# A change to a kernel

A Trainium2 kernel in Tile. Each change is traced through the code before it is run; then its result is given, and at the end why.

## The inputs

From the reference program:

~~~python
D_MODEL = 2048
BATCH = 1
SEQ = 1024
DEPTH = 2
GRID_W = 64
CTX_LEN = 256
HEAD_DIM = 128
HALF_DIM = HEAD_DIM // 2
AXIS_FREQS = HEAD_DIM // 4
ROPE_THETA = 10000.0
N_HEADS_A = 8
N_KV_A = 2
N_HEADS_B = 8
N_KV_B = 2
G_A = N_HEADS_A // N_KV_A
G_B = N_HEADS_B // N_KV_B
Q_BLOCK = 128
WINDOW = 128
BAND = Q_BLOCK + 2 * WINDOW
ATTN_SCALE = HEAD_DIM ** -0.5
NEG_INF = -1e30
Q_W = (N_HEADS_A + N_HEADS_B) * HEAD_DIM
KV_A_W = N_KV_A * HEAD_DIM
KV_B_W = N_KV_B * HEAD_DIM
KV_W = 2 * KV_A_W + 2 * KV_B_W
ATTN_WIDTH = Q_W
EVEN_IN = Q_W + KV_W + ATTN_WIDTH
POOL_WIDTH = D_MODEL
POOL_SIZES = (2, 4, 8, 16)
N_POOL_GROUPS = len(POOL_SIZES)
POOL_GROUP = POOL_WIDTH // N_POOL_GROUPS
ODD_IN = 2 * POOL_WIDTH
EPS = 1e-6
N_EVEN = (DEPTH + 1) // 2
N_ODD = DEPTH // 2
kernel_name = 'hybrid_dit_gqa_window_pool_prefix'
_drawn_inputs = setup_inputs
def setup_inputs(seed: int = 0) -> dict:
    key = jax.random.key(seed)
    ks = jax.random.split(key, 24)
    f32 = jnp.float32
    def nrm(k, shape, s):
        return jax.random.normal(k, shape, f32) * s
    return {
        'x': nrm(ks[0], (BATCH, SEQ, D_MODEL), 1.0),
        'c': nrm(ks[1], (BATCH, D_MODEL), 1.0),
        'ctx': nrm(ks[2], (BATCH, CTX_LEN, D_MODEL), 1.0),
        'c_ctx': nrm(ks[3], (D_MODEL,), 1.0),
        'ev_mod_w': nrm(ks[4], (N_EVEN, D_MODEL, 3 * D_MODEL), 0.5 * D_MODEL ** -0.5),
        'ev_mod_b': nrm(ks[5], (N_EVEN, 3 * D_MODEL), 0.02),
        'ev_pre_g': 1.0 + nrm(ks[6], (N_EVEN, D_MODEL), 0.05),
        'ev_post_g': 1.0 + nrm(ks[7], (N_EVEN, D_MODEL), 0.05),
        'ev_w_in': nrm(ks[8], (N_EVEN, D_MODEL, EVEN_IN), D_MODEL ** -0.5),
        'ev_q_norm': 1.0 + nrm(ks[9], (N_EVEN, HEAD_DIM), 0.05),
        'ev_k_norm': 1.0 + nrm(ks[10], (N_EVEN, HEAD_DIM), 0.05),
        'ev_sink': nrm(ks[11], (N_EVEN, N_HEADS_B), 0.5),
        'ev_w_out': nrm(ks[12], (N_EVEN, ATTN_WIDTH, D_MODEL), ATTN_WIDTH ** -0.5),
        'od_mod_w': nrm(ks[13], (N_ODD, D_MODEL, 3 * D_MODEL), 0.5 * D_MODEL ** -0.5),
        'od_mod_b': nrm(ks[14], (N_ODD, 3 * D_MODEL), 0.02),
        'od_pre_g': 1.0 + nrm(ks[15], (N_ODD, D_MODEL), 0.05),
        'od_post_g': 1.0 + nrm(ks[16], (N_ODD, D_MODEL), 0.05),
        'od_w_in': nrm(ks[17], (N_ODD, D_MODEL, ODD_IN), D_MODEL ** -0.5),
        'od_pool_w': nrm(ks[18], (N_ODD, N_POOL_GROUPS, POOL_GROUP, POOL_GROUP), POOL_GROUP ** -0.5),
        'od_pool_scale': 1.0 + nrm(ks[19], (N_ODD, POOL_WIDTH), 0.1),
        'od_w_out': nrm(ks[20], (N_ODD, POOL_WIDTH, D_MODEL), POOL_WIDTH ** -0.5),
    }
def setup_inputs(seed=0):
    import zlib
    import numpy as np
    out = dict(_drawn_inputs(seed))
    spreads = {}
    factors = {'ev_pre_g': 3.188,
     'ev_post_g': 3.586,
     'ev_q_norm': 8.0,
     'ev_k_norm': 8.0,
     'ev_sink': 64.0,
     'od_mod_b': 2.739,
     'od_pre_g': 2.758,
     'od_post_g': 3.972}
    for name, (base, spread) in spreads.items():
        noise = np.random.default_rng([zlib.crc32(name.encode()), seed]).standard_normal(out[name].shape)
        drawn = base * np.exp(spread * noise) if base else spread * noise
        out[name] = __import__('jax').numpy.asarray(drawn.astype(out[name].dtype))
    for name, factor in factors.items():
        out[name] = (out[name] * factor).astype(out[name].dtype)
    return out
~~~

## The kernel

This version passes the check below. Parts that the changes do not touch are left out, as marked.

~~~python
from contextlib import ExitStack
import numpy as np
import concourse.bass as bass
import concourse.tile as tile
from concourse import mybir
from concourse._compat import with_exitstack
F32 = mybir.dt.float32
F32R = mybir.dt.float32r
AF = mybir.ActivationFunctionType
ALU = mybir.AluOpType
AX = mybir.AxisListType
PSUM = bass.MemoryType.PSUM
P = 128
D = 2048
L = 1024
C = 256
KC = D // P
NH = 2
HL = L // NH
HD = 128
GRID_W = 64
EPS = 1e-6
SC = float(HD) ** -0.5
# ... lines 24 to 30 stand in the diff
    inv = np.float32(10000.0) ** (-np.arange(32, dtype=np.float32) / np.float32(32))
    ang = np.concatenate([row[:, None] * inv, col[:, None] * inv], axis=-1)
    cos, sin = np.cos(ang).T, np.sin(ang).T
    rope = np.stack([np.concatenate([cos, cos]), np.concatenate([sin, -sin])], axis=1)
    i, j = np.arange(P)[:, None], np.arange(P)[None, :]
    before, after, free = np.where(j >= i, 0.0, NEG), np.where(j <= i, 0.0, NEG), np.zeros((P, P))
    band = np.concatenate([before, free, free, free, before, free, after, free, free], axis=1)
    t = np.arange(L)
    edge = np.zeros((P, 4, 16))
    for g, w in enumerate(POOLS):
        n = np.clip(t + w // 2, 0, L) - np.clip(t - w // 2, 0, L)
        edge[:, g, :8] = w / n[:8]
        edge[:, g, 8:] = w / n[-8:]
    f = np.float32
    return {
        "ident": np.eye(P, dtype=f),
# ... lines 47 to 51 left out
def tile_backbone(ctx, tc, ins, out):
    nc = tc.nc
    x, ctx_in = ins["x"][0], ins["ctx"][0]
    const = ctx.enter_context(tc.tile_pool(name="const", bufs=1))
    def pool(stack, name, bufs=1, space=None, side=None):
        kw = {} if space is None else {"space": space}
        if side:
            kw["side"] = side
        return stack.enter_context(tc.tile_pool(name=name, bufs=bufs, reuse_waits="tile", **kw))
    def dram(shape, name):
        return tc.dram_tile(shape, F32, name=name)
    def f32(ap):
        return ap.bitcast(F32)
    load = nc.sync.dma_start
    store = nc.scalar.dma_start
    ident = const.tile([P, P], F32, name="ident")
    load(ident, ins["ident"])
    ones = const.tile([P, P], F32, name="ones")
# ... lines 70 to 72 left out
    pick = const.tile([P, 3], F32, name="pick")
# ... lines 74 to 79 left out
    sink = const.tile([P, 8], F32, name="sink")
    s0 = const.tile([P, KC, 2], F32, name="s0")
    b0 = const.tile([P, KC, 2], F32, name="b0")
# ... lines 83 to 87 left out
    EV_PRE, EV_B = v1[:, 32:48], v1[:, 48:80]
    OD_PRE, PSCALE, OD_B = v2[:, 0:16], v2[:, 16:32], v2[:, 32:64]
    QG, KG = v2[:, 64:65], v2[:, 65:66]
    hcd = [dram([P, 4, 2, C], f"hcd{j}") for j in range(4)]
    kd = [dram([P, 2, L + C], f"kd{j}") for j in range(4)]
    vd = [dram([P, 2, 10, P], f"vd{j}") for j in range(4)]
    qd = [[dram([P, 4, 4, 2, P], f"qd{g}_{n}") for n in range(NH)] for g in range(4)]
    zd = [[dram([P, 4, 4, P], f"zd{g}_{n}") for n in range(NH)] for g in range(4)]
    yd = [[dram([P, 4, 2, HL], f"yd{g}_{n}") for n in range(NH)] for g in range(4)]
    gpd = [[dram([1, 512], f"gpd{i}_{j}") for j in range(4)] for i in range(2)]
    x1d = [dram([P, D], f"x1d{t}") for t in range(8)]
    sd = [dram([P, HL], f"sd{m}") for m in range(4)]
    y1d = [[dram([P, 4, 2, HL], f"y1d{g}_{n}") for n in range(NH)] for g in range(4)]
    def split(dst_h, dst_l, src, hi="act", lo=None):
        if hi == "act":
            nc.scalar.copy(dst_h, src)
        else:
            nc.gpsimd.tensor_scalar(dst_h, src, 1.0, 1.0, op0=ALU.mult, op1=ALU.mult)
        (lo or nc.vector).tensor_tensor(dst_l, src, f32(dst_h), op=ALU.subtract)
    wp = pool(ctx, "w")
    def w_tiles(w, cols, kc=KC, hi="act"):
        nk = 1
        while 2 * nk * cols <= 1024 and 2 * nk <= kc:
            nk *= 2
        sub = max(1, WT // cols)
        for k0 in range(0, kc, nk):
            raw = wp.tile([P, 1024], F32, tag="wr", name="wr", bufs=2)
            raw = raw[:, : nk * cols]
            load(raw.rearrange("p (k m) -> p k m", k=nk), w[k0 * P : (k0 + nk) * P, :].rearrange("(k p) m -> p k m", p=P))
            for s in range(0, nk, sub):
                h = wp.tile([P, WT], F32R, tag="wh", name="wh", bufs=WB)[:, : sub * cols]
                l = wp.tile([P, WT], F32R, tag="wl", name="wl", bufs=WB)[:, : sub * cols]
# ... lines 120 to 129 stand in the diff
                            start=(k == 0 and i == 0), stop=(k == kc - 1 and i == 2),
                        )
    def newton(r, v, tp, n, tag):
        t = tp.tile([P, n], F32, tag=tag, name=tag, bufs=2)
        nc.scalar.activation(r, v, AF.Sqrt)
        nc.vector.reciprocal(r, r)
        nc.vector.tensor_tensor(t, r, r, op=ALU.mult)
        nc.vector.tensor_tensor(t, t, v, op=ALU.mult)
        nc.vector.tensor_scalar(t, t, -0.5, 1.5, op0=ALU.mult, op1=ALU.add)
        nc.vector.tensor_tensor(r, r, t, op=ALU.mult)
    def rstd_rows(r, ss, tp, n, tag):
        v = tp.tile([P, n], F32, tag=tag + "v", name=tag + "v", bufs=2)
        nc.vector.tensor_scalar(v, ss, 1.0 / D, EPS, op0=ALU.mult, op1=ALU.add)
        newton(r, v, tp, n, tag)
    with ExitStack() as st:
        actx = pool(st, "actx", 16)
        psg = pool(st, "psg0", 6, PSUM)
        psm = pool(st, "psm0", 2, PSUM)
        def mtile(name):
            return psm.tile([P, HL], F32, tag="m", name=name)
        s_p0 = st.enter_context(ExitStack())
        p0 = pool(s_p0, "p0", side="right")
        def columns(dst, parts):
            n = sum(k for _, k in parts)
            r = p0.tile([P, P], F32, tag="vr", name="vr")
            at = 0
            for ap, k in parts:
                load(r[at : at + k, :], ap.rearrange("(r p) -> r p", p=P))
                at += k
            t = mtile("vt")
# ... lines 160 to 165 left out
        with ExitStack() as s2:
            xp = pool(s2, "xp", 8)
            ssx = p0.tile([P, 8], F32, name="ssx")
            rx = p0.tile([P, 8], F32, name="rx")
            xt = []
            for t in range(8):
                a = xp.tile([P, D], F32, tag="x", name="x")
                load(a, x[t * P : (t + 1) * P, :])
                j = p0.tile([P, D], mybir.dt.bfloat16, tag="junk", name="junk")
                nc.scalar.activation(j, a, AF.Square, accum_out=ssx[:, t : t + 1])
                rstd_rows(rx[:, t : t + 1], ssx[:, t : t + 1], p0, 1, "nx")
                nc.vector.tensor_scalar(a, a, rx[:, t : t + 1], None, op0=ALU.mult)
                xt.append(a)
            xT = [actx.tile([P, NH, HL], F32, tag="a", name="xT") for _ in range(KC)]
            for n in range(NH):
                for k in range(KC):
                    t = mtile("tx")
                    for tb in range(4):
                        nc.tensor.transpose(t[:, tb * P : (tb + 1) * P], xt[4 * n + tb][:, k * P : (k + 1) * P], ident)
                    if k % 2:
                        nc.vector.tensor_copy(xT[k][:, n], t)
                    else:
                        nc.scalar.copy(xT[k][:, n], t)
        s_h = st.enter_context(ExitStack())
        acth = pool(s_h, "acth", 16)
        columns(v2, [
            (ins["od_pre_g"][0], 16), (ins["od_pool_scale"][0], 16), (ins["od_mod_b"][0][: 2 * D], 32),
            (ins["ev_q_norm"][0], 1), (ins["ev_k_norm"][0], 1),
        ])
        sink_r = p0.tile([1, 8], F32, name="sink_r")
        load(sink_r, ins["ev_sink"])
# ... lines 197 to 206 stand in the diff
                    for kk in range(2):
                        k, w = 2 * q + kk, raw[:, kk, :]
                        if k in on_pe:
                            nc.tensor.matmul(o[:2, :], lhsT=csil[:, k, :], rhs=w, start=k == on_pe[0], stop=False)
                        elif k == 0:
                            nc.vector.tensor_scalar(ac, w, csil[:, k, 0:1], None, op0=ALU.mult)
# ... lines 213 to 235 stand in the diff
                ws = []
                for n in range(NH):
                    w = p0.tile([P, HL], F32, tag="nw", name="nw", bufs=2)
                    nc.scalar.activation(w, xT[k][:, n], AF.Identity, bias=b0[:, k, 0:1], scale=s0[:, k, 0:1])
                    ws.append(w)
                hT[k] = [(acth if k < 8 else actx).tile([P, 2, HL], F32R, tag="a", name="h") for _ in range(NH)]
                for n in range(NH):
                    split(hT[k][n][:, 0], hT[k][n][:, 1], ws[n], "pool")
        w_in = ins["ev_w_in"][0]
        def project(c0, nm):
            outs = {(m, n): psg.tile([P, HL], F32, tag="g", name="g") for m in range(nm) for n in range(NH)}
            gemm(outs, w_tiles(w_in[:, c0 * P : (c0 + nm) * P], nm * P), lambda n, k, t: hT[k][n][:, t])
            return outs
        first = {(m, n): psg.tile([P, HL], F32, tag="g", name="g") for m in range(3) for n in range(NH)}
        tiles = w_tiles(w_in[:, : 3 * P], 3 * P)
        def first_part(j):
# ... lines 252 to 287 stand in the diff
        rope = ev.tile([P, 2, L], F32, name="rope_t")
        load(rope, ins["rope"])
        def etile(tag, bufs=1, dt=F32, shape=None):
            return ev.tile(shape or [P, HL], dt, tag=tag, name=tag, bufs=bufs)
        def rotated(src, n, g=None):
            a, t, r = etile("ra"), etile("rt"), etile("rr")
            cs, sn = (rope[:, i, n * HL : (n + 1) * HL] for i in range(2))
            for o, lo, i in ((a, 0, P), (t, 64, 0), (t, 0, 64)):
                if o is a:
                    os_, is_, tb = o, src, cs
                else:
                    os_, is_, tb = o[i : i + 64, :], src[lo : lo + 64, :], sn[lo : lo + 64, :]
                if g is None:
                    nc.vector.tensor_tensor(os_, is_, tb, op=ALU.mult)
                else:
                    gg = g if o is a else g[lo : lo + 64, :]
                    nc.vector.scalar_tensor_tensor(os_, is_, gg, tb, op0=ALU.mult, op1=ALU.mult)
            nc.gpsimd.tensor_tensor(r, a, t, op=ALU.add)
            return r
        def k_out(src, j, c0, w):
            o = etile("hl", 2, F32R, [P, 2, HL])
            split(o[:, 0, :w], o[:, 1, :w], src, lo=nc.gpsimd)
            store(kd[j][:, :, c0 : c0 + w], f32(o[:, :, :w]))
        def k_norm(g, w):
            sq = etile("sq")
            nc.scalar.activation(sq[:, :w], g[:, :w], AF.Square)
            ss = mtile("ks")
            nc.tensor.matmul(ss[:, :w], lhsT=ones, rhs=sq[:, :w], start=True, stop=True)
            r = etile("kr")
            nc.scalar.activation(r[:, :w], ss[:, :w], AF.Sqrt, bias=eps, scale=1.0 / HD)
            nc.vector.reciprocal(r[:, :w], r[:, :w])
            kn = etile("kn")
            nc.vector.scalar_tensor_tensor(kn[:, :w], g[:, :w], KG, r[:, :w], op0=ALU.mult, op1=ALU.mult)
            return kn
        def v_out(g, j, kb0, w):
            vt = etile("kn")
            nc.scalar.copy(vt[:, :w], g[:, :w])
            t = mtile("tv")
            for i in range(w // P):
                nc.tensor.transpose(t[:, i * P : (i + 1) * P], vt[:, i * P : (i + 1) * P], ident)
            o = etile("hl", 2, F32R, [P, 2, HL])
            nc.scalar.copy(o[:, 0, :w], t[:, :w])
# ... lines 330 to 335 stand in the diff
            for q in range(8):
                raw = etile("mraw", 2, F32, [P, 2, 512])
                load(raw, ins[layer + "_mod_w"][0][q * 256 : (q + 1) * 256, base : base + 512].rearrange("(k p) m -> p k m", p=P))
                for kk in range(2):
                    k = 2 * q + kk
                    if k == 0:
                        nc.vector.tensor_scalar(a, raw[:, kk, :], csil[:, k, 0:1], None, op0=ALU.mult)
                    else:
                        nc.vector.scalar_tensor_tensor(a, raw[:, kk, :], csil[:, k, 0:1], a, op0=ALU.mult, op1=ALU.add)
            o = mtile("mr")
            ks = slice(4 * j, 4 * j + 4)
            if kind == 2:
                r = etile("row", 1, F32, [1, 2, HL])
                load(r[:, 0], ins[layer + "_mod_b"][0:1, base : base + 512])
                load(r[:, 1], ins[layer + "_post_g"][0:1, j * 512 : (j + 1) * 512])
                nc.tensor.matmul(o[:1, :], lhsT=ones[:, 0:1], rhs=a, start=True, stop=True)
                nc.vector.tensor_tensor(r[:, 0], o[:1, :], r[:, 0], op=ALU.add)
                nc.vector.tensor_tensor(r[:, 0], r[:, 0], r[:, 1], op=ALU.mult)
                store(gpd[0 if layer == "ev" else 1][j], r[:, 0])
                return
            for i in range(4):
                nc.tensor.matmul(o[:, i : i + 1], lhsT=a[:, i * P : (i + 1) * P], rhs=ones[:, 0:1], start=True, stop=True)
            if kind == 0:
                nc.vector.tensor_tensor(b1[:, ks], o[:, :4], OD_B[:, ks], op=ALU.add)
            else:
                nc.vector.tensor_tensor(s1[:, ks], o[:, :4], OD_B[:, 16 + 4 * j : 20 + 4 * j], op=ALU.add)
                nc.vector.scalar_tensor_tensor(s1[:, ks], s1[:, ks], 1.0, OD_PRE[:, ks], op0=ALU.add, op1=ALU.mult)
        rest = [("ev", 2, j) for j in range(4)] + [("od", kind, j) for kind in range(3) for j in range(4)]
        def q_out(g, h, n):
            if h < 8:
                sq = etile("sq")
                nc.scalar.activation(sq, g, AF.Square)
                t = mtile("qs")
                for i in range(4):
                    nc.tensor.matmul(t[:, i : i + 1], lhsT=sq[:, i * P : (i + 1) * P], rhs=ones[:, 0:1], start=True, stop=True)
                nc.vector.tensor_copy(rq[:, h * 8 + n * 4 : h * 8 + n * 4 + 4], t[:, :4])
            r = rotated(g, n, QG if h < 8 else None)
            o = etile("hl", 2, F32R, [P, 2, HL])
            split(o[:, 0], o[:, 1], r, lo=nc.gpsimd)
            for t in range(2):
                store(qd[h // 4][n][:, :, h % 4, t, :], f32(o[:, t]).rearrange("p (b d) -> p b d", d=P))
        for (m, n), g in first.items():
            q_out(g, m, n)
# ... lines 379 to 384 stand in the diff
        nc.vector.tensor_scalar(nscq, scq, -SC, None, op0=ALU.mult)
        nc.vector.tensor_scalar(scq, scq, SC, None, op0=ALU.mult)
        kv = [("k", 0), ("v", 0), ("k", 2), ("v", 2)]
        for i, (kind, j0) in enumerate(kv):
            for (m, n), g in project(16 + 2 * i, 2).items():
                j = j0 + m
                if kind == "v":
                    v_out(g, j, 4 * n, HL)
                elif j < 2:
                    k_out(rotated(k_norm(g, HL), n), j, n * HL, HL)
                else:
                    k_out(rotated(g, n), j, n * HL, HL)
            mod_rest(*rest.pop(0))
        for m0 in range(0, 16, 2):
            for (m, n), g in project(24 + m0, 2).items():
                zt = etile("zt", 2)
                nc.scalar.activation(zt, g, AF.Silu)
                store(zd[(m0 + m) // 4][n][:, :, (m0 + m) % 4, :], zt.rearrange("p (b d) -> p b d", d=P))
# ... lines 403 to 405 left out
        hcp = pool(st, "hcp")
        hc = []
        for j in range(4):
            h = hcp.tile([P, 4, 2, C], F32R, name=f"hc{j}")
            load(f32(h), hcd[j])
            hc.append(h)
        for i, (kind, j0) in enumerate(kv):
            outs = {(m, 0): psg.tile([P, HL], F32, tag="g", name="gc")[:, :C] for m in range(2)}
            gemm(outs, w_tiles(w_in[:, (16 + 2 * i) * P : (18 + 2 * i) * P], 2 * P), lambda n, k, t: hc[k // 4][:, k % 4, t])
            for (m, _), g in outs.items():
                j = j0 + m
                if kind == "v":
                    v_out(g, j, 8, C)
                elif j < 2:
                    k_out(k_norm(g, C)[:, :C], j, L, C)
                else:
                    kn = etile("kn")
                    nc.scalar.copy(kn[:, :C], g)
                    k_out(kn[:, :C], j, L, C)
    s_act = ctx.enter_context(ExitStack())
    acta = pool(s_act, "acta", 16)
    def y_tiles(p, d, n):
        ys = []
        for k in range(KC):
            t = p.tile([P, 2, HL], F32R, tag="a", name="y")
            load(f32(t), d[k // 4][n][:, k % 4])
            ys.append(t)
        return ys
# ... lines 434 to 439 stand in the diff
        pso = pool(st, "pso", 1, PSUM)
        band = ap.tile([P, 9 * P], F32, name="band", bufs=1)
# ... lines 442 to 451 stand in the diff
                if dense:
                    pt = ap.tile([P, L + C], F32, tag="pa", name="pa", bufs=5)
                    if h % 2 == 0:
                        cs = psc.tile([P, 2, C], F32, tag="c", name="c")
                        for hh in range(2):
                            for i, (a, b) in enumerate(PASSES):
                                nc.tensor.matmul(cs[:, hh], lhsT=qt[:, h + hh, a], rhs=kt[:, b, L:], start=i == 0, stop=i == 2)
                    for i, (a, b) in enumerate(PASSES):
                        for c2 in range(2):
                            sl = slice(c2 * 512, (c2 + 1) * 512)
                            nc.tensor.matmul(s[:, sl], lhsT=qt[:, h, a], rhs=kt[:, b, sl], start=i == 0, stop=i == 2)
                    idx = (g * 4 + h) * 8 + n
                    nc.vector.reduce_max(l[:, 0:1], s, axis=AX.X)
# ... lines 465 to 472 stand in the diff
                    nb = (b_hi - b_lo) * P
                    used, hh = nb + C, (g - 2) * 4 + h
                    for i, (a, b) in enumerate(PASSES):
                        nc.tensor.matmul(s[:, 512 - nb : 512], lhsT=qt[:, h, a], rhs=kt[:, b, b_lo * P : b_hi * P], start=i == 0, stop=i == 2)
                    for i, (a, b) in enumerate(PASSES):
                        nc.tensor.matmul(s[:, 512 : 512 + C], lhsT=qt[:, h, a], rhs=kt[:, b, L:], start=i == 0, stop=i == 2)
                    m0 = (5 if n == 0 else 0 if n == 7 else 4) * P
                    nc.vector.tensor_tensor_reduce(
# ... lines 481 to 494 stand in the diff
            for i, kb in enumerate(blocks):
                t = pst.tile([P, 4 * P], F32, tag="t", name="t")
                for h in range(4):
# ... lines 498 to 514 stand in the diff
                units += [(pair, n), (pair + 2, n)]
# ... lines 516 to 525 stand in the diff
        for u, (g, n) in enumerate(units):
            cur, ahead = ahead, start(u + 1) if u + 1 < len(units) else None
            values(g, n, kvt[g][1], *cur)
# ... lines 529 to 535 stand in the diff
            gp = ev.tile([P, 512], F32, tag="gp", name="gp", bufs=1)
            load(gp, gps[cg].partition_broadcast(P))
            outs = [psg.tile([P, 512], F32, tag="g", name="g") for _ in range(4)]
            for k0, nk, wt in w_tiles(w[:, cg * 512 : (cg + 1) * 512], 512):
                for t in range(4):
                    for kk in range(nk):
                        k = k0 + kk
                        for i, (a, b) in enumerate(PASSES):
                            nc.tensor.matmul(
                                outs[t], lhsT=y[k][:, a, t * P : (t + 1) * P], rhs=wt[b][:, kk, :],
                                start=(k == 0 and i == 0), stop=(k == KC - 1 and i == 2),
                            )
# ... lines 548 to 557 stand in the diff
                    finish(4 * n + t, og[t], sm[:, 1:2])
        return og
# ... lines 560 to 583 stand in the diff
                    nc.tensor.transpose(t[:, tb * P : (tb + 1) * P], og[tb][k // 4][:, (k % 4) * P : (k % 4 + 1) * P], ident)
                w = ev.tile([P, HL], F32, tag="nw", name="nw", bufs=2)
                nc.scalar.activation(w, t, AF.Identity, bias=b1[:, k : k + 1], scale=s1[:, k : k + 1])
                hT[k][n] = (acta, actb)[n].tile([P, 2, HL], F32R, tag="a", name="h")
                split(hT[k][n][:, 0], hT[k][n][:, 1], w, "pool")
# ... lines 589 to 595 stand in the diff
        u = ev.tile([P, L + 2 * PAD], F32, name="u")
        nc.gpsimd.memset(u[:, :PAD], 0.0)
        nc.gpsimd.memset(u[:, PAD + L :], 0.0)
        def project1(c0, ns=(0, 1)):
            outs = {(m, n): psg.tile([P, HL], F32, tag="g", name="g") for m in range(2) for n in ns}
            gemm(outs, w_tiles(w_in1[:, c0 * P : (c0 + 2) * P], 2 * P), lambda n, k, t: hT[k][n][:, t])
            return outs
        def gate(g):
            zt = ev.tile([P, HL], F32, tag="zt", name="zt", bufs=2)
            nc.scalar.activation(zt, g, AF.Silu)
            return zt
        for m0 in (0, 2):
            for (m, n), g in project1(16 + m0, (0,)).items():
                store(sd[m0 + m], gate(g))
        def pooled(g, outs, m):
            w = POOLS[g]
            for n in range(NH):
                nc.scalar.copy(u[:, PAD + n * HL : PAD + (n + 1) * HL], outs[m, n])
            po = ev.tile([P, 2, L], F32R, tag="po", name="po", bufs=4)
            W = HL + 2 * PAD
            for n in range(NH):
                cur, lo = u[:, n * HL : n * HL + W], 0
                for step in range(g + 1):
                    d = 1 << step
                    nx = ev.tile([P, W], F32, tag=f"s{step % 2}", name="s")
                    eng = nc.gpsimd if step % 2 else nc.vector
                    eng.tensor_tensor(nx[:, lo + d :], cur[:, lo + d :], cur[:, lo : W - d], op=ALU.add)
                    cur, lo = nx, lo + d
                off = PAD + w // 2 - 1
                at = off if n == 0 else off + HL - 8
                nc.vector.tensor_tensor(cur[:, at : at + 8], cur[:, at : at + 8], edge[:, g * 16 + 8 * n : g * 16 + 8 * n + 8], op=ALU.mult)
                cur = cur[:, off : off + HL]
                nc.vector.scalar_tensor_tensor(cur, cur, 1.0 / w, u[:, PAD + n * HL : PAD + (n + 1) * HL], op0=ALU.mult, op1=ALU.subtract)
                sl = slice(n * HL, (n + 1) * HL)
                split(po[:, 0, sl], po[:, 1, sl], cur)
            return po
        for g in range(4):
# ... lines 633 to 636 left out
            for c2 in range(2):
# ... lines 638 to 641 left out
                    gs[m, n] = p
                mx = {(m, n): psg.tile([P, HL], F32, tag="g", name="mx") for m in range(2) for n in range(NH)}
                gemm(mx, w_tiles(ins["od_pool_w"][0][g][:, cc * P : (cc + 2) * P], 2 * P, 4), lambda n, k, t: po[k][:, t, n * HL : (n + 1) * HL], 4)
                for (m, n), p in mx.items():
                    if (m, n) in gs:
                        zt = gate(gs[m, n])
                    else:
                        zt = ev.tile([P, HL], F32, tag="zt", name="zt", bufs=2)
                        load(zt, sd[cc + m])
                    nc.vector.scalar_tensor_tensor(zt, p, PSCALE[:, 4 * g + cc + m : 4 * g + cc + m + 1], zt, op0=ALU.mult, op1=ALU.mult)
                    yt = ev.tile([P, 2, HL], F32R, tag="yt", name="yt")
                    split(yt[:, 0], yt[:, 1], zt)
# ... lines 654 to 670 stand in the diff
]
def kernel(**inputs):
    import concourse.bacc as bacc
    from concourse.bass_utils import run_bass_kernel_spmd
    nc = bacc.Bacc("TRN2", target_bir_lowering=False, num_devices=1)
    arrays, aps = {}, {}
    given = {name: inputs[name] for name in _INS} | _constants()
    for name, a in given.items():
        a = np.ascontiguousarray(a)
        arrays[f"in_{name}_dram"] = a
        aps[name] = nc.dram_tensor(f"in_{name}_dram", a.shape, mybir.dt.from_np(a.dtype), kind="ExternalInput").ap()
    out = nc.dram_tensor("out_0_dram", (1, L, D), F32, kind="ExternalOutput").ap()
# ... lines 683 to 686 left out
~~~

## The check

Each version is built for the chip and then run in the instruction-level simulator with its race detector on. The run must end, and the outputs must be finite and agree with the reference within bounds. A version can fail by a data race, a semaphore race, a deadlock, NaN or inf, wrong values, a read of memory that it has not written, or a refusal by the build. The simulator fills memory that was never written with NaN and refuses most reads of bytes that still belong to an earlier tile. Tile gives a tile its slot at its first write; tiles of one tag take their slots in the order in which the code first writes them, while other ready work may be reordered; a deadlock over slots is found when the kernel is built.

## Change 1, to the kernel above

~~~diff
--- before.py
+++ after.py
@@ -24,7 +24,7 @@
 NEG = -1e30
 POOLS = (2, 4, 8, 16)
 PASSES = ((0, 0), (0, 1), (1, 0))
-WT, WB = 512, 5
+WT, WB = 512, 4
 def _constants():
     row = np.repeat(np.arange(L // GRID_W), GRID_W).astype(np.float32)
     col = np.tile(np.arange(GRID_W), L // GRID_W).astype(np.float32)
@@ -120,10 +120,10 @@
                 split(h, l, raw[:, s * cols : (s + sub) * cols], hi)
                 yield k0 + s, sub, [t.rearrange("p (k m) -> p k m", k=sub) for t in (h, l)]
     def gemm(outs, tiles, rhs, kc=KC):
-        for k0, nk, w in tiles:
+        for part in tiles:
+            group = part if isinstance(part, list) else [part]
             for (m, n), o in outs.items():
-                for kk in range(nk):
-                    k = k0 + kk
+                for k, kk, w in [(k0 + kk, kk, w) for k0, nk, w in group for kk in range(nk)]:
                     for i, (a, b) in enumerate(PASSES):
                         nc.tensor.matmul(
                             o, lhsT=w[a][:, kk, m * P : (m + 1) * P], rhs=rhs(n, k, b),
@@ -197,10 +197,11 @@
         on_pe = (2, 5, 8, 11, 14)
         def modulation(j):
             ks = slice(4 * j, 4 * j + 4)
+            later = []
             for kind, base in ((1, D), (0, 0)):
                 o = mtile("mo")
-                ac = p0.tile([P, 512], F32, tag="mac", name="mac", bufs=1)
-                ax = p0.tile([P, 512], F32, tag="max", name="max", bufs=1)
+                ac = p0.tile([P, 512], F32, tag="mac", name="mac", bufs=2)
+                ax = p0.tile([P, 512], F32, tag="max", name="max", bufs=2)
                 for q in range(8):
                     raw = p0.tile([P, 2, 512], F32, tag="mraw", name="mraw", bufs=4)
                     load(raw, ins["ev_mod_w"][0][q * 256 : (q + 1) * 256, base + j * 512 : base + (j + 1) * 512].rearrange("(k p) m -> p k m", p=P))
@@ -213,23 +214,31 @@
                             nc.scalar.activation(ax, w, AF.Copy, scale=csil[:, k, 1:2])
                         else:
                             nc.vector.scalar_tensor_tensor(ac, w, csil[:, k, 0:1], ac, op0=ALU.mult, op1=ALU.add)
-                            pr = p0.tile([P, 512], F32, tag="mpr", name="mpr", bufs=2)
+                            pr = p0.tile([P, 512], F32, tag="mpr", name="mpr", bufs=3)
                             nc.scalar.activation(pr, w, AF.Copy, scale=csil[:, k, 1:2])
                             nc.gpsimd.tensor_tensor(ax, ax, pr, op=ALU.add)
-                nc.tensor.matmul(o[:2, :], lhsT=pick[:, 1:3], rhs=ac, start=False, stop=False)
-                nc.tensor.matmul(o[:2, :], lhsT=pick[:, 0:2], rhs=ax, start=False, stop=True)
+                nc.tensor.matmul(o[:2, :], lhsT=pick[:, 1:3], rhs=ac, start=False, stop=True)
                 row = p0.tile([2, 512], F32, tag="row", name="row", bufs=1)
                 nc.scalar.copy(row, o[:2, :])
                 t = mtile("mt")
                 for i in range(4):
                     nc.tensor.transpose(t[:, 2 * i : 2 * i + 2], row[:, i * P : (i + 1) * P], ident[:2, :2])
                 tv = t[:, :8].rearrange("p (k i) -> p i k", i=2)
+                dst, bias = (s0, EV_B[:, 16 + 4 * j : 20 + 4 * j]) if kind else (b0, EV_B[:, ks])
                 for i in range(2):
-                    if kind:
-                        nc.vector.tensor_tensor(s0[:, ks, i], tv[:, i], EV_B[:, 16 + 4 * j : 20 + 4 * j], op=ALU.add)
-                        nc.vector.scalar_tensor_tensor(s0[:, ks, i], s0[:, ks, i], 1.0, EV_PRE[:, ks], op0=ALU.add, op1=ALU.mult)
-                    else:
-                        nc.vector.tensor_tensor(b0[:, ks, i], tv[:, i], EV_B[:, ks], op=ALU.add)
+                    nc.vector.tensor_tensor(dst[:, ks, i], tv[:, i], bias, op=ALU.add)
+                if kind:
+                    nc.vector.scalar_tensor_tensor(s0[:, ks, 0], s0[:, ks, 0], 1.0, EV_PRE[:, ks], op0=ALU.add, op1=ALU.mult)
+                later.append((dst, ax))
+            def rest_of_context():
+                for dst, ax in later:
+                    t = mtile("mx")
+                    for i in range(4):
+                        nc.tensor.matmul(t[:, i : i + 1], lhsT=ax[:, i * P : (i + 1) * P], rhs=ones[:, 0:1], start=True, stop=True)
+                    nc.vector.tensor_tensor(dst[:, ks, 1], dst[:, ks, 1], t[:, :4], op=ALU.add)
+                    if dst is s0:
+                        nc.vector.scalar_tensor_tensor(s0[:, ks, 1], s0[:, ks, 1], 1.0, EV_PRE[:, ks], op0=ALU.add, op1=ALU.mult)
+            return rest_of_context
         hT = [None] * KC
         def modulated(j):
             for k in range(4 * j, 4 * j + 4):
@@ -252,36 +261,18 @@
             part = []
             while sum(nk for _, nk, _ in part) < 4:
                 part.append(next(tiles))
-            gemm(first, part, lambda n, k, t: hT[k][n][:, t])
-        modulation(0)
+            gemm(first, [part], lambda n, k, t: hT[k][n][:, t])
+        later = modulation(0)
         for j in range(4):
             modulated(j)
+            later()
             if j < 3:
-                modulation(j + 1)
+                later = modulation(j + 1)
             first_part(j)
         t = mtile("st")
         nc.tensor.matmul(t[:, :8], lhsT=ones[0:1, :], rhs=sink_r, start=True, stop=True)
         nc.vector.tensor_copy(sink, t[:, :8])
         nc.vector.tensor_scalar(nsink, t[:, :8], -1.0, None, op0=ALU.mult)
-        for tb in range(2):
-            a = p0.tile([P, D], F32, tag="ct", name="ct")
-            load(a, ctx_in[tb * P : (tb + 1) * P, :])
-            sr = p0.tile([P, 2], F32, tag="sr", name="sr", bufs=2)
-            j = p0.tile([P, D], mybir.dt.bfloat16, tag="junk", name="junk")
-            nc.scalar.activation(j, a, AF.Square, accum_out=sr[:, 0:1])
-            rstd_rows(sr[:, 1:2], sr[:, 0:1], p0, 1, "nx")
-            nc.vector.tensor_scalar(a, a, sr[:, 1:2], None, op0=ALU.mult)
-            for j in range(4):
-                t = mtile("tc")
-                w = p0.tile([P, 4, P], F32, tag="cw", name="cw")
-                for kk in range(4):
-                    k = 4 * j + kk
-                    nc.tensor.transpose(t[:, kk * P : (kk + 1) * P], a[:, k * P : (k + 1) * P], ident)
-                    nc.scalar.activation(w[:, kk], t[:, kk * P : (kk + 1) * P], AF.Identity, bias=b0[:, k, 1:2], scale=s0[:, k, 1:2])
-                o = p0.tile([P, 2, 4, P], F32R, tag="co", name="co")
-                split(o[:, 0], o[:, 1], w, "pool")
-                for i in range(2):
-                    store(hcd[j][:, :, i, tb * P : (tb + 1) * P], f32(o[:, i]))
         s_p0.close()
         s_ev = st.enter_context(ExitStack())
         ev = pool(s_ev, "ev0", side="right")
@@ -330,6 +321,29 @@
             nc.vector.tensor_tensor(o[:, 1, :w], t[:, :w], f32(o[:, 0, :w]), op=ALU.subtract)
             for i in range(2):
                 store(vd[j][:, i, kb0 : kb0 + w // P, :], f32(o[:, i, :w]).rearrange("p (b d) -> p b d", d=P))
+        def context(tb):
+            rows_ = ctx_in[tb * P : (tb + 1) * P, :]
+            sr = etile("sr", 2, F32, [P, 6])
+            for j in range(4):
+                a = etile("ct", 2)
+                load(a, rows_[:, j * 512 : (j + 1) * 512])
+                nc.scalar.activation(etile("sq"), a, AF.Square, accum_out=sr[:, j : j + 1])
+            nc.vector.reduce_sum(sr[:, 4:5], sr[:, 0:4], axis=AX.X)
+            rstd_rows(sr[:, 5:6], sr[:, 4:5], ev, 1, "nx")
+            for j in range(4):
+                a = etile("ct", 2)
+                load(a, rows_[:, j * 512 : (j + 1) * 512])
+                nc.vector.tensor_scalar(a, a, sr[:, 5:6], None, op0=ALU.mult)
+                t = mtile("tc")
+                w = etile("kn")
+                for kk in range(4):
+                    k, sl = 4 * j + kk, slice(kk * P, (kk + 1) * P)
+                    nc.tensor.transpose(t[:, sl], a[:, sl], ident)
+                    nc.scalar.activation(w[:, sl], t[:, sl], AF.Identity, bias=b0[:, k, 1:2], scale=s0[:, k, 1:2])
+                o = etile("hl", 2, F32R, [P, 2, HL])
+                split(o[:, 0], o[:, 1], w, "pool")
+                for i in range(2):
+                    store(hcd[j][:, :, i, tb * P : (tb + 1) * P], f32(o[:, i]).rearrange("p (k q) -> p k q", q=P))
         def mod_rest(layer, kind, j):
             base = kind * D + j * 512
             a = etile("macc")
@@ -379,6 +393,8 @@
         for h0 in range(3, 16, 2):
             for (m, n), g in project(h0, min(2, 16 - h0)).items():
                 q_out(g, h0 + m, n)
+            if h0 in (5, 7):
+                context((h0 - 5) // 2)
             mod_rest(*rest.pop(0))
         nc.vector.tensor_scalar(rq, rq, 1.0 / HD, EPS, op0=ALU.mult, op1=ALU.add)
         newton(scq, rq, ev, 64, "nq")
@@ -434,6 +450,7 @@
     ys = [None, None]
     with ExitStack() as st:
         ap = pool(st, "attn")
+        kvp = pool(st, "attnkv")
         pss = pool(st, "pss", 2, PSUM)
         psc = pool(st, "psc", 1, PSUM)
         pst = pool(st, "pst", 2, PSUM)
@@ -442,10 +459,11 @@
         load(band, ins["band"])
         def scores(g, n, kt):
             dense = g < 2
-            qt = ap.tile([P, 4, 2, P], F32R, tag="qt", name="qt", bufs=2)
+            qt = kvp.tile([P, 4, 2, P], F32R, tag="qt", name="qt", bufs=2)
             load(f32(qt), qd[g][n // 4][:, n % 4])
             b_lo, b_hi = max(n - 1, 0), min(n + 2, 8)
             ps = []
+            ls = ap.tile([P, 2, 4], F32, tag="ls", name="ls", bufs=3)
             for h in range(4):
                 s = pss.tile([P, 1024], F32, tag="s", name="s")
                 l = ap.tile([P, 4], F32, tag="l", name="l", bufs=12)
@@ -465,8 +483,8 @@
                     nc.vector.reduce_max(l[:, 1:2], cs[:, h % 2], axis=AX.X)
                     nc.vector.tensor_scalar(l[:, 0:1], l[:, 0:1], l[:, 1:2], nscq[:, idx : idx + 1], op0=ALU.max, op1=ALU.mult)
                     sc = scq[:, idx : idx + 1]
-                    nc.scalar.activation(pt[:, :L], s, AF.Exp, bias=l[:, 0:1], scale=sc, accum_out=l[:, 2:3])
-                    nc.scalar.activation(pt[:, L:], cs[:, h % 2], AF.Exp, bias=l[:, 0:1], scale=sc, accum_out=l[:, 3:4])
+                    nc.scalar.activation(pt[:, :L], s, AF.Exp, bias=l[:, 0:1], scale=sc, accum_out=ls[:, 0, h : h + 1])
+                    nc.scalar.activation(pt[:, L:], cs[:, h % 2], AF.Exp, bias=l[:, 0:1], scale=sc, accum_out=ls[:, 1, h : h + 1])
                     used = L + C
                 else:
                     pt = ap.tile([P, 5 * P], F32, tag="pb", name="pb", bufs=5)
@@ -481,14 +499,13 @@
                         pt[:, :used], s[:, 512 - nb : 512 + C], band[:, m0 : m0 + used], 1.0, -3e38, op0=ALU.add, op1=ALU.max, accum_out=l[:, 0:1]
                     )
                     nc.vector.tensor_scalar(l[:, 0:1], l[:, 0:1], -SC, nsink[:, hh : hh + 1], op0=ALU.mult, op1=ALU.min)
-                    nc.scalar.activation(pt[:, :used], pt[:, :used], AF.Exp, bias=l[:, 0:1], scale=SC, accum_out=l[:, 2:3])
-                    nc.scalar.activation(l[:, 3:4], sink[:, hh : hh + 1], AF.Exp, bias=l[:, 0:1], scale=1.0)
-                nc.vector.tensor_tensor(l[:, 2:3], l[:, 2:3], l[:, 3:4], op=ALU.add)
-                nc.vector.reciprocal(l[:, 2:3], l[:, 2:3])
-                nc.gpsimd.tensor_scalar(pt[:, :used], pt[:, :used], l[:, 2:3], 1.0, op0=ALU.mult, op1=ALU.mult)
+                    nc.scalar.activation(pt[:, :used], pt[:, :used], AF.Exp, bias=l[:, 0:1], scale=SC, accum_out=ls[:, 0, h : h + 1])
+                    nc.scalar.activation(ls[:, 1, h : h + 1], sink[:, hh : hh + 1], AF.Exp, bias=l[:, 0:1], scale=1.0)
                 ps.append(pt)
-            return ps, (list(range(8)) if dense else list(range(b_lo, b_hi))) + [8, 9]
-        def values(g, n, vt, ps, blocks):
+            nc.vector.tensor_tensor(ls[:, 0], ls[:, 0], ls[:, 1], op=ALU.add)
+            nc.vector.reciprocal(ls[:, 0], ls[:, 0])
+            return ps, ls, (list(range(8)) if dense else list(range(b_lo, b_hi))) + [8, 9]
+        def values(g, n, vt, ps, ls, blocks):
             zt = ap.tile([P, 4, P], F32, tag="zt", name="zt", bufs=2)
             load(zt, zd[g][n // 4][:, n % 4])
             o = pso.tile([P, 4 * P], F32, tag="o", name="o")
@@ -498,17 +515,21 @@
                     nc.tensor.transpose(t[:, h * P : (h + 1) * P], ps[h][:, i * P : (i + 1) * P], ident)
                 tr = ap.tile([P, 4 * P], F32, tag="tr", name="tr", bufs=2)
                 nc.scalar.copy(tr, t)
-                th = ap.tile([P, 4 * P], F32R, tag="th", name="th", bufs=2)
-                tl = ap.tile([P, 4 * P], F32R, tag="tl", name="tl", bufs=2)
+                th = ap.tile([P, 4 * P], F32R, tag="th", name="th", bufs=3)
+                tl = ap.tile([P, 4 * P], F32R, tag="tl", name="tl", bufs=3)
                 split(th, tl, tr, "pool")
                 for jj, (a, b) in enumerate(((0, th), (1, th), (0, tl))):
                     nc.tensor.matmul(o, lhsT=vt[:, a, kb], rhs=b, start=(i == 0 and jj == 0), stop=(i == len(blocks) - 1 and jj == 2))
+            t = pst.tile([P, 4 * P], F32, tag="t", name="tl")
+            for h in range(4):
+                nc.tensor.transpose(t[:, h * P : (h + 1) * P], ls[:, 0, h : h + 1].to_broadcast([P, P]), ident)
+            nc.vector.tensor_tensor(zt, t.rearrange("p (h q) -> p h q", q=P), zt, op=ALU.mult)
             y = ap.tile([P, 4 * P], F32, tag="y", name="y", bufs=1)
             nc.vector.tensor_tensor(y, o, zt.rearrange("p h q -> p (h q)"), op=ALU.mult)
             yo = ap.tile([P, 2, 4 * P], F32R, tag="yo", name="yo", bufs=1)
             split(yo[:, 0], yo[:, 1], y, "pool")
             for t in range(2):
-                nc.gpsimd.dma_start(yd[g][n // 4][:, :, t, (n % 4) * P : (n % 4 + 1) * P], f32(yo[:, t]).rearrange("p (h q) -> p h q", q=P))
+                load(yd[g][n // 4][:, :, t, (n % 4) * P : (n % 4 + 1) * P], f32(yo[:, t]).rearrange("p (h q) -> p h q", q=P))
         units, kvt = [], {}
         for pair in range(2):
             for n in range(8):
@@ -516,10 +537,12 @@
         def start(u):
             g, n = units[u]
             if n == 0:
-                kt = ap.tile([P, 2, L + C], F32R, tag="kt", name="kt", bufs=2)
-                load(f32(kt), kd[g])
-                vt = ap.tile([P, 2, 10, P], F32R, tag="vt", name="vt", bufs=2)
-                load(f32(vt), vd[g])
+                kt = kvp.tile([P, 2, L + C], F32R, tag="kt", name="kt", bufs=2)
+                load(f32(kt[:, :, :L]), kd[g][:, :, :L])
+                load(f32(kt[:, :, L:]), kd[g][:, :, L:])
+                vt = kvp.tile([P, 2, 10, P], F32R, tag="vt", name="vt", bufs=2)
+                load(f32(vt[:, :, :8]), vd[g][:, :, :8])
+                load(f32(vt[:, :, 8:]), vd[g][:, :, 8:])
                 kvt[g] = kt, vt
             return scores(g, n, kvt[g][0])
         ahead = start(0)
@@ -529,7 +552,9 @@
             if (g, n) == (3, 3):
                 ys[0] = y_tiles(acta, yd, 0)
     actb = pool(s_act, "actb", 16)
-    def out_proj(ev, psg, w, y, gps, n, finish):
+    psg = pool(ctx, "psg1", 6, PSUM)
+    pst = pool(ctx, "pst1", 2, PSUM)
+    def out_proj(ev, w, y, gps, n, finish):
         ss = ev.tile([P, 4, 4], F32, tag="ss", name="ss", bufs=2)
         og = [[None] * 4 for _ in range(4)]
         for cg in range(4):
@@ -548,10 +573,11 @@
             for t in range(4):
                 o = ev.tile([P, 512], F32, tag="og", name="og", bufs=18)
                 nc.vector.tensor_tensor(o, outs[t], gp, op=ALU.mult)
-                j = ev.tile([P, 512], F32, tag="junk", name="junk", bufs=1)
+                j = ev.tile([P, 512], mybir.dt.bfloat16, tag="junk", name="junk", bufs=1)
                 nc.scalar.activation(j, outs[t], AF.Square, accum_out=ss[:, t, cg : cg + 1])
                 og[t][cg] = o
-                if cg == 3:
+            if cg == 3:
+                for t in range(4):
                     sm = ev.tile([P, 2], F32, tag="sm", name="sm", bufs=4)
                     nc.vector.reduce_sum(sm[:, 0:1], ss[:, t], axis=AX.X)
                     rstd_rows(sm[:, 1:2], sm[:, 0:1], ev, 1, "no")
@@ -560,24 +586,22 @@
     hT = [[None] * NH for _ in range(KC)]
     with ExitStack() as st:
         ev = pool(st, "ev1")
-        psg = pool(st, "psg1", 6, PSUM)
-        pst = pool(st, "pst1", 2, PSUM)
         ys[1] = y_tiles(actb, yd, 1)
         def add_norm(t, og, r):
             s2 = ev.tile([P, 6], F32, tag="s2", name="s2", bufs=4)
             for cg in range(4):
-                xr = ev.tile([P, 512], F32, tag="xr", name="xr", bufs=2)
+                xr = ev.tile([P, 512], F32, tag="xr", name="xr", bufs=4)
                 load(xr, x[t * P : (t + 1) * P, cg * 512 : (cg + 1) * 512])
                 nc.vector.scalar_tensor_tensor(og[cg], og[cg], r, xr, op0=ALU.mult, op1=ALU.add)
                 store(x1d[t][:, cg * 512 : (cg + 1) * 512], og[cg])
-                j = ev.tile([P, 512], F32, tag="junk", name="junk", bufs=1)
+                j = ev.tile([P, 512], mybir.dt.bfloat16, tag="junk", name="junk", bufs=1)
                 nc.scalar.activation(j, og[cg], AF.Square, accum_out=s2[:, cg : cg + 1])
             nc.vector.reduce_sum(s2[:, 4:5], s2[:, 0:4], axis=AX.X)
             rstd_rows(s2[:, 5:6], s2[:, 4:5], ev, 1, "no")
             for cg in range(4):
                 nc.gpsimd.tensor_scalar(og[cg], og[cg], s2[:, 5:6], 1.0, op0=ALU.mult, op1=ALU.mult)
         for n in range(NH):
-            og = out_proj(ev, psg, ins["ev_w_out"][0], ys[n], gpd[0], n, add_norm)
+            og = out_proj(ev, ins["ev_w_out"][0], ys[n], gpd[0], n, add_norm)
             for k in range(KC):
                 t = pst.tile([P, HL], F32, tag="t", name="t")
                 for tb in range(4):
@@ -589,7 +613,6 @@
     w_in1 = ins["od_w_in"][0]
     with ExitStack() as st:
         ev = pool(st, "ev2")
-        psg = pool(st, "psg2", 8, PSUM)
         edge = ev.tile([P, 64], F32, name="edge")
         load(edge, ins["edge"])
         PAD = 16
@@ -654,17 +677,16 @@
                     store(y1d[g][n][:, cc + m], f32(yt))
     with ExitStack() as st:
         ev = pool(st, "ev3")
-        psg = pool(st, "psg3", 8, PSUM)
         ys = [y_tiles(acta, y1d, 0), y_tiles(actb, y1d, 1)]
         def add_out(t, og, r):
             for cg in range(4):
                 sl = slice(cg * 512, (cg + 1) * 512)
-                xr = ev.tile([P, 512], F32, tag="xr", name="xr", bufs=2)
+                xr = ev.tile([P, 512], F32, tag="xr", name="xr", bufs=4)
                 load(xr, x1d[t][:, sl])
                 nc.vector.scalar_tensor_tensor(og[cg], og[cg], r, xr, op0=ALU.mult, op1=ALU.add)
                 store(out[0][t * P : (t + 1) * P, sl], og[cg])
         for n in range(NH):
-            out_proj(ev, psg, ins["od_w_out"][0], ys[n], gpd[1], n, add_out)
+            out_proj(ev, ins["od_w_out"][0], ys[n], gpd[1], n, add_out)
 _INS = [
     "x", "c", "ctx", "c_ctx", "ev_mod_w", "ev_mod_b", "ev_pre_g", "ev_post_g", "ev_w_in", "ev_q_norm", "ev_k_norm",
     "ev_sink", "ev_w_out", "od_mod_w", "od_mod_b", "od_pre_g", "od_post_g", "od_w_in", "od_pool_w", "od_pool_scale", "od_w_out",
~~~

### Trace

1. Hunks in order.
 - `WB` 5→4: slots of tags `wh` and `wl`.
 - `gemm` takes groups of parts, with k inside (m, n).
 - `modulation`: `mac`, `max` bufs 2, `mpr` bufs 3; the `ax` matmul leaves the `mo` bank; `rest_of_context` adds it to `s0[..., 1]`, `b0[..., 1]` later.
 - `first_part` passes `[part]`; the context block leaves `p0` and becomes `context(tb)` in `ev0`, called at h0 = 5 and 7.
 - Attention: pool `attnkv`; tile `ls` [P,2,4] replaces columns 2 and 3 of `l`; probabilities stay unnormalised; 1/l enters through `zt`; `th`, `tl` bufs 3; the `yd` store moves to the sync queue; `kt`, `vt` loads are split.
 - PSUM `psg1` (6) and `pst1` (2) now live on `ctx` for all later phases, replacing 8-bank `psg2`, `psg3`.
 - `out_proj`: bf16 `junk`, `finish` after all four t; `xr` bufs 4.

2. Is a group larger than its slots? For `first`, cols = 384, so nk = 2 and sub = 512//384 = 1; each yield carries one k. `while sum(nk for _, nk, _ in part) < 4` collects four yields: four `wh`, four `wl`, against WB = 4. The matmul of (0,0) reads all four and (2,1) is the last reader. The next group's first tile then reuses slot 0, and nothing in the first group awaits a fifth. The fit is exact. A yield is a tuple, so `isinstance(part, list)` is false for ordinary callers and they are wrapped. With k = 0 in the first group and k = 15 last in the fourth, start and stop fire once per bank.

3. Modulation values. With the pick matmul for `ac` alone, row 1 of `o` holds only the on_pe terms of the context. `dst[:, ks, i]` gets row plus bias for both i, and the `+1`, times EV_PRE step is done at once only for column 0. Later, `matmul(t[:, i:i+1], lhsT=ax[:, i*P:(i+1)*P], rhs=ones[:, 0:1])` gives the partition sum of `ax` per column, added to column 1, then scaled when `dst is s0` (same object). The sum agrees with the old order of operations. `stop=True` now sits on the last matmul of `mo`.

4. Does `max` with two slots deadlock? `modulation(0)` makes `ax` for kinds 1 and 0, both live until `later()`, which precedes `modulation(1)`. Trip j = 3 also calls `later()`. Two live, two slots. The `m` tag goes mo, mt, mo, mt, mx, mx; each `mo` ends at the row copy and each `mx` at its add, so two banks suffice. `ks` is bound per call and the inner `later` is local to `modulation`.

5. `context(tb)`: h0 = 5 gives 0, h0 = 7 gives 1. All of `s0`, `b0` column 1 is written by then. `sr` columns 0–3 are written by accum_out, column 4 by reduce_sum, column 5 by `rstd_rows` before the scale reads it. The row is loaded twice through `ct`, 512 columns each time. `w` is filled in four 128-column pieces before `split`; `o[:, i]` viewed as [P,4,128] matches `hcd[j][:, :, i, tb*P:...]`. Both halves are stored before `load(f32(h), hcd[j])` in code order, and the DRAM tile carries the dependency. GpSimd sees only SBUF here.

6. Attention sums. `ls[:, 0, h]` and `ls[:, 1, h]` are both written in each branch for h = 0..3; the add and reciprocal over [P,4] follow the loop. Live `ls` tiles: the current unit and the one ahead, so 2 of 3. `pa` and `pb` alternate between units, so five slots hold the four live ones.

7. Is 1/l laid on the right axis? `o` is vt transposed times th: partition d, column h*128+q. `ls[:, 0, h:h+1].to_broadcast([P, P])` has in[q, j] = 1/l[q]; its transpose is t[j, q] = 1/l[q], the same on every partition. `zt` is [d, h, q], so the product scales column q. The stride-0 read is an ordinary free-dimension step on the SBUF operand, fp32 in and out. The multiply has one PSUM input (`t`) and one SBUF input; the next has `o` alone from PSUM. The Trainium skill allows one PSUM tensor input for VectorE. Unnormalised entries stay at most 1, since each max is subtracted.

8. K and V: `kt` takes two slots; start(16) for g = 1 is coded before values(15), but slot 0 belongs to g = 0, last used in unit 14. start(17) replaces g = 2 after values(15). The split loads cover columns 0–1023 and 1024–1279, blocks 0–7 and 8–9, hence every byte. The `yd` store on sync depends on `yo`, which depends only on earlier work; `y_tiles` at (3,3) follows the stores of n ≤ 3 for all four g.

9. PSUM at six banks in the second layer. pss 4 + psc 1 + pst 2 + pso 1 close before 6 + 2 open. The pooled part can hold `gs` while `mx` is written. How `gs` is filled is left out in part; take four entries as the worst case. Then two banks remain for four `mx`. mx[0,0] and mx[0,1] start; mx[1,0] waits for a bank. Is its release behind it? gs[0,0] is freed by `gate(gs[m, n])`, which reads only gs and writes `zt`, bufs 2. Coded later, it is ready work on ScalarE and may go ahead. Gates (0,0) and (0,1) fill both `zt` slots and free two banks: exactly mx[1,0] and mx[1,1]. Then mx[0,0] completes, its multiply and split free `zt`, and gates (1,0), (1,1) run. No cycle; for g = 0 the printed `sd` path suggests two gs plus four mx, six.

10. Late names: `values` uses the attention `pst`, and runs only before `pst` is rebound; `out_proj` and `project1` read the new `psg`. ev3 needs four outs of six.

11. Space, bytes per partition, limit about 212,992. Attention: pa 25,600, pb 12,800, band 4,608, zt 4,096, tr 4,096, th and tl 12,288, y 2,048, yo 4,096, l 384, ls 96, qt 8,192, kt 20,480, vt 20,480 = 119,264; acta 65,536; wp 8,192 + 16,384 = 24,576; sum 209,376. The constants, partly unseen, look like about 3,000: near 212,400. Net growth is 96, since `wh`/`wl` give back 4,096. ev1: 131,072 + 24,576 + og 36,864 + gp 2,048 + junk 1,024 + xr 8,192 + nw 4,096 + about 512 = 208,384, plus constants, near 211,400; its net is below the old total. ev0 gains ct 4,096 and about 200, and loses 4,096; near 211,000. All fit on this count, attention with the thinnest margin.

12. `out_proj`: at cg == 3 all `ss[:, t, 0:4]` are written before `reduce_sum`. `sm` has four slots for four t. `junk` as bf16 is only a discarded output; accum_out stays F32, as in `p0`.

13. Weighing: no fault was followed to a failure. The riskiest accesses are the `mx` banks in a six-slot pool, closed by `zt = gate(gs[m, n])` being ready early with two `zt` slots, and the tight attention space, which grows by 96 bytes. The forecast is a pass, with a slot deadlock or a space refusal as the likeliest alternatives.

Verdict before the run: it passes the check (chance of passing: 77 in 100).

### Result

The version passed the check.

## Why change 1 passed

A near version deadlocked:

~~~text
DeadlockException: Deadlock detected!
Tile max_711 (needed by I-715, InstActivation from kernel.py::214) is waiting for a slot of tag 'max' (without tag= or offset=, a tile's tag is its name) of pool 'p0' (bufs=2); all of that tag's slots are held by max_518, max_595.
Tile mpr_737 (needed by I-738, InstActivation from kernel.py::218) is waiting for a slot of tag 'mpr' (without tag= or offset=, a tile's tag is its name) of pool 'p0' (bufs=3); all of that tag's slots are held by mpr_717, mpr_724, mpr_730.
[cut]
~~~

From that version to this one:

~~~diff
--- before.py
+++ after.py
@@ -266,9 +266,8 @@
         for j in range(4):
             modulated(j)
-            now = later
+            later()
             if j < 3:
                 later = modulation(j + 1)
             first_part(j)
-            now()
         t = mtile("st")
         nc.tensor.matmul(t[:, :8], lhsT=ones[0:1, :], rhs=sink_r, start=True, stop=True)
~~~

The easiest place to break is the lifetime of `ax` in `p0`. Each `modulation(j)` first writes two tiles of tag `max` (kinds 1 and 0), now with `bufs=2`. Both stay live after the call returns, because their last reader is the matmul with `lhsT=ax` in `rest_of_context`.

The rule, from the message and the settled behaviour of Tile: a first write waits until a slot of its tag is free, and a build in which the releasing reader cannot come first deadlocks. Here `later()` stands between `modulated(j)` and `later = modulation(j + 1)`, so both slots have had their last read, in code order, before the third tile is first written.

The near version kept `now = later` and called `now()` after `first_part(j)`. Its message shows `max_711` waiting on `max_518` and `max_595`, which are likely the two from `modulation(0)`. The three `mpr` tiles are then held by adds into the blocked `ax`.

The late matmuls could not slip ahead, likely because their `mx` tiles share tag `m` with the new `mo` and `mt`, and that tag is first written in code order. That `mo` needs later `raw` tiles, and the four `mraw` slots are likely held by readers stuck in the same chain. The message shown does not print that link. The build found the deadlock, so the near version gave no program.

On a chip. No chip run of this version is shown, and a pass in the simulator leaves that open.

The trace in hindsight. The forecast was right. Step 4 decided it: "both live until `later()`, which precedes `modulation(1)`. [...] Two live, two slots." That is the line the near version moved. Step 3 is loose where it says that the sum "agrees with the old order of operations": the bias is now added before the `ax` sum, where it was added after it, so the sum is the same but the order of the additions is not. Step 13 ranked the `mx` banks and attention space as riskiest, while the near run broke at step 4's place. The result settles both doubts for this build: the space fits, and six banks suffice for the pooled part. Step 9 rested on left-out lines (how `gs` is filled), and step 11 on a guess of about 3,000 bytes for constants; the recounted attention sum is 209,376 without them.

To carry over. When a change defers the last read of a tile past the function that writes it, count the live tiles of its tag at the next first write, and if they fill its slots, check that the deferred call is coded before that write or can still come first.
